# A change to a kernel

A Trainium2 kernel in Tile. Each change is traced through the code before it is run; then its result is given, and at the end why.

## The inputs

From the reference program:

~~~python
D_MODEL = 1024
BATCH = 1
SEQ = 128
DEPTH = 1
DEC_BATCH = 1
DEC_SEQ = 1024
PAST_LEN = 128
GRID_W = 64
MLA_HEADS = 8
Q_LORA = 384
KV_LORA = 256
QK_NOPE = 64
QK_ROPE = 32
V_DIM = 64
QK_SCALE = (QK_NOPE + QK_ROPE) ** -0.5
QBLK = 128
ROPE_BASE = 10000.0
HG_HEADS = 8
HG_DK = 64
HG_DV = 64
CHUNK = 16
D_FF = 2816
EPS = 1e-6
N_MOD = 9
MLA_W = MLA_HEADS * V_DIM
HG_KW = HG_HEADS * HG_DK
HG_W = HG_HEADS * HG_DV
IN_SPLITS = (Q_LORA, KV_LORA, QK_ROPE, HG_KW, HG_KW, HG_KW, HG_W, HG_W, D_MODEL, D_MODEL)
D_IN = Q_LORA + KV_LORA + QK_ROPE + 3 * HG_KW + 2 * HG_W + 2 * D_MODEL
kernel_name = "hybrid_mla_hgrn2_prefix_dit_step"
_drawn_inputs = setup_inputs
def setup_inputs(seed: int = 0) -> dict:
    key = jax.random.key(seed)
    ks = list(jax.random.split(key, 32))
    D = D_MODEL
    def nrm(shape, s=1.0):
        return s * jax.random.normal(ks.pop(), shape, jnp.float32)
    def gain(shape):
        return 1.0 + nrm(shape, 0.1)
    return {
        "x_prompt": nrm((BATCH, SEQ, D)),
        "x_sample": nrm((DEC_BATCH, DEC_SEQ, D)),
        "cache_ckv": nrm((DEC_BATCH, DEPTH, PAST_LEN, KV_LORA)),
        "cache_krope": nrm((DEC_BATCH, DEPTH, PAST_LEN, QK_ROPE)),
        "state_hgrn": nrm((DEC_BATCH, DEPTH, 2, HG_HEADS, HG_DK, HG_DV), 0.5),
        "c": nrm((DEC_BATCH, D)),
        "c_ctx": nrm((D,)),
        "w_ada": nrm((DEPTH, D, N_MOD * D), 0.5 * D ** -0.5),
        "b_ada": nrm((DEPTH, N_MOD * D), 0.01),
        "norm_g": gain((DEPTH, 3, D)),
        "ffn1_w1": nrm((DEPTH, D, D_FF), D ** -0.5),
        "ffn1_w3": nrm((DEPTH, D, D_FF), D ** -0.5),
        "ffn1_w2": nrm((DEPTH, D_FF, D), D_FF ** -0.5),
        "ffn2_w1": nrm((DEPTH, D, D_FF), D ** -0.5),
        "ffn2_w3": nrm((DEPTH, D, D_FF), D ** -0.5),
        "ffn2_w2": nrm((DEPTH, D_FF, D), D_FF ** -0.5),
        "w_in": nrm((DEPTH, D, D_IN), D ** -0.5),
        "q_norm_g": gain((DEPTH, Q_LORA)),
        "w_qb": nrm((DEPTH, Q_LORA, MLA_HEADS * (QK_NOPE + QK_ROPE)), Q_LORA ** -0.5),
        "kv_norm_g": gain((DEPTH, KV_LORA)),
        "w_kvb": nrm((DEPTH, KV_LORA, MLA_HEADS * (QK_NOPE + V_DIM)), KV_LORA ** -0.5),
        "w_up_attn": nrm((DEPTH, MLA_W, D), MLA_W ** -0.5),
        "hg_gamma": nrm((2, DEPTH + 1, HG_KW), 0.5),
        "hg_norm_g": gain((DEPTH, HG_DV)),
        "w_up_rec": nrm((DEPTH, HG_W, D), HG_W ** -0.5),
        "w_out": nrm((DEPTH, D, D), D ** -0.5),
        "final_g": gain((D,)),
    }
def setup_inputs(seed=0):
    import zlib
    import numpy as np
    out = dict(_drawn_inputs(seed))
    spreads = {}
    factors = {'cache_ckv': 8.0,
     'cache_krope': 8.0,
     'state_hgrn': 8.0,
     'b_ada': 2.716,
     'q_norm_g': 8.0,
     'w_qb': 2.747,
     'hg_norm_g': 5.551}
    for name, (base, spread) in spreads.items():
        noise = np.random.default_rng([zlib.crc32(name.encode()), seed]).standard_normal(out[name].shape)
        drawn = base * np.exp(spread * noise) if base else spread * noise
        out[name] = __import__('jax').numpy.asarray(drawn.astype(out[name].dtype))
    for name, factor in factors.items():
        out[name] = (out[name] * factor).astype(out[name].dtype)
    return out
~~~

## The kernel

This version passes the check below. Parts that the changes do not touch are left out, as marked.

~~~python
from contextlib import ExitStack
from functools import partial
from itertools import chain, islice
import concourse.bass as bass
import concourse.tile as tile
from concourse import mybir
from concourse.bass import ts
F32 = mybir.dt.float32
F32R = mybir.dt.float32r
BF16 = mybir.dt.bfloat16
U8 = mybir.dt.uint8
AF = mybir.ActivationFunctionType
# ... lines 13 to 16 left out
P = 128
D = 1024
KT = D // P
TL = 1024
TC = 128
T = TL + TC
# ... lines 23 to 27 left out
ORDER = (2, 0, 1)
# ... lines 29 to 35 left out
QW = T // 4
QUARTERS = [(q * QW, (q + 1) * QW) for q in range(4)]
QS = 3, 0, 1, 2
QORDER = [QUARTERS[q] for q in QS]
# ... lines 40 to 42 left out
GROUPS = (3, 2), (7, 3), (13, 3)
# ... lines 44 to 47 left out
    lo, hi = span(c)
# ... lines 49 to 56 left out
def drain(g, other):
    while True:
        try:
            next(g)
        except StopIteration as e:
            return e.value
        next(other, None)
def weave(gens):
    gens = list(gens)
    while gens:
        for g in list(gens):
            try:
                yield next(g)
            except StopIteration:
                gens.remove(g)
REC = (QUARTERS[1][0], QUARTERS[2][1])
class Trunk:
    def __init__(self, tc, a, o):
        self.tc, self.nc, self.a, self.o = tc, tc.nc, a, o
    def run(self):
        self.part, self.mode, self.chunks, self.bg = {}, "ffn1", ORDER, iter(())
        nc, tc, a = self.nc, self.tc, self.a
        with ExitStack() as st:
            self.cp = st.enter_context(tc.tile_pool(name="cp", bufs=1))
            self.wp = st.enter_context(tc.tile_pool(name="wp", bufs=1))
            self.tp = st.enter_context(tc.tile_pool(name="tp", bufs=27))
            self.dp = st.enter_context(tc.tile_pool(name="dp", bufs=1, space=DRAM))
            self.consts()
            self.xs = self.dp.tile([KT, P, T], F32, name="xs")
            self.modt = self.cp.tile([P, 9, KT, 2], F32, name="modt")
            self.gs = self.cp.tile([P, 3, KT, 2], F32, name="gs")
            with ExitStack() as s1:
# ... lines 89 to 95 stand in the diff
                self.ffn_pools(s1)
                self.merge()
                self.ffn_fast(1, 8, 3)
    def start(self):
        nc, a, pp, fp = self.nc, self.a, self.pp, self.fp
        pin = self.tc.keep_in_program_order
        sc = fp.tile([P, KT, 32], F32, name="sc")
        nc.vector.memset(sc, 0.0)
        pin(nc.scalar.activation(sc[:, :, 0:2], self.cc, AF.Silu))
        sel = fp.tile([P, 2, 2], F32, name="sel")
        iv = self.ident.rearrange("p (v h r) -> p v h r", v=2, h=2)
        nc.vector.tensor_add(sel, iv[:, :, 0, 0:2], iv[:, :, 1, 0:2])
        b1 = fp.tile([P, KT], F32, name="b1")
        nc.vector.tensor_scalar(b1, self.bada[:, 1], 1.0, None, ALU.add)
        raw = [self.wp.tile([P, KT, P], F32, tag="raw", bufs=2, name="raw") for _ in range(2)]
        self.x = [self.tt(F32, f"x{k}") for k in range(KT)]
        self.new_rs()
        self.alloc_b(0)
        wa = {}
        def load(what):
            for c in what:
                if c in "ab":
                    j = "ab".index(c)
                    pin(nc.sync.dma_start(raw[j], a["w13"][0, 0, j]))
                elif c == "w":
                    k = len(wa)
                    wa[k] = [self.wide("wada")[:, :D].rearrange("p (k n) -> p k n", k=KT) for _ in range(2)]
                    for v in range(2):
                        pin(nc.sync.dma_start(wa[k][v], a["w_a01"][k, v]))
                else:
                    k = int(c)
                    pin(nc.sync.dma_start(self.x[k][:, :T], a["xT"][k]))
# ... lines 128 to 156 left out
        def square(k, v, n):
            c = ts(v, n)
            sq = self.rs[:, c] if k == 0 else self.half("sq")[:, :n]
            pin(nc.scalar.activation(sq, self.x[k][:, c], AF.Square))
            return c, sq
        def add(c, sq):
            pin(nc.vector.tensor_add(self.rs[:, c], self.rs[:, c], sq))
        def unit(j, q, k):
            (wh, wl), (xh, xl), n = ws[j], self.B[q][k // 4], cols[q]
            term = wh[:, k], wl[:, k], xh[:, k % 4, :n], xl[:, k % 4, :n]
            self.mm3(ps[j, q], [term], start=k == 0, stop=k == KT - 1, pin=pin)
        var = {}
        def stat(c):
            p = pp.tile([P, CW], F32, tag="ps1", bufs=1, name="nps")
            pin(nc.tensor.matmul(p, self.ones, self.rs[:, ts(c, CW)], start=True, stop=True))
            var[c] = self.half("var")[:, :CW]
            pin(nc.scalar.copy(var[c], p))
        def root(c):
            r, v = self.rs[:, ts(c, CW)], var[c]
# ... lines 176 to 181 left out
        def next_raw(j):
            t = self.wp.tile([P, KT, P], F32, tag="raw", bufs=2, name="raw")
# ... lines 184 to 186 left out
        def gate(q):
            t = self.gated[q] = self.slim("sl")
            pin(nc.vector.tensor_mul(t, ps[0, q][:, :QW], self.rs[:, slice(*QUARTERS[q])]))
        self.lnexp()
        load("wa0wb1w2w")
        ws, homes = [], ("up", "dn", "up", "dn", "up", "dn", "st")
        cols = {q: QW + 2 * (q == QS[0]) for q in QS}
        units = [(j, q) for q in QS for j in range(2)][:7]
        ps = {u: self.bank(t, "ps", cols[u[1]]) for u, t in zip(units, homes)}
        vectors(0, sums(0))
        for k in range(KT):
# ... lines 198 to 203 left out
            sq = [square(k, c, CW) for c in ORDER] if last else [square(k, v, 2 * QW) for v in range(2)]
            if k and not last:
                row = sums(k + 1)
            if k:
                for v in sq:
                    add(*v)
            order = sorted(units) if k == 0 else units
            for n, (j, q) in enumerate(order):
# ... lines 212 to 218 left out
                if last and 2 < n < 6:
                    stat(ORDER[n - 3])
                    if n == 5:
                        w1 = self.hl(next_raw(0), [P, KT, P], nc.vector, pin)
                    root(ORDER[n - 3])
# ... lines 224 to 231 left out
        ps[1, QS[-1]] = self.bank("ps1", "ps")
# ... lines 233 to 236 left out
    def new_rs(self):
        self.rs = self.tt(F32, "rs")
    def tt(self, dt, name):
        return self.tp.tile([P, TW], dt, tag="T", name=name)
    def consts(self):
# ... lines 242 to 248 left out
        self.ones = cp.tile([P, P], F32, name="ones")
        nc.vector.memset(self.ones, 1.0 / D)
# ... lines 251 to 253 left out
        self.ng = self.vec[:, 72:96].rearrange("p (m k) -> p m k", m=3)
        self.fg = self.vec[:, 96:104]
        self.qg = self.vec[:, 104:107]
        self.kg = self.vec[:, 107:109]
        self.hg = self.vec[:, 109:110]
        g0, g1 = self.vec[:, 110:118], self.vec[:, 118:126]
        mx = cp.tile([P, 8], F32, name="lbmx")
        e0 = cp.tile([P, 8], F32, name="lbe0")
        e1 = cp.tile([P, 8], F32, name="lbe1")
        nc.vector.tensor_tensor(mx, g0, g1, ALU.max)
        nc.vector.tensor_sub(e0, g0, mx)
        nc.vector.tensor_sub(e1, g1, mx)
        nc.scalar.activation(e0, e0, AF.Exp)
        nc.scalar.activation(e1, e1, AF.Exp)
        nc.vector.tensor_add(mx, e0, e1)
        nc.vector.reciprocal(mx, mx)
        self.lb = cp.tile([P, 8], F32, name="lb")
        self.lb1 = cp.tile([P, 8], F32, name="lb1")
        nc.vector.tensor_mul(self.lb, e0, mx)
        nc.vector.tensor_scalar(self.lb1, self.lb, -1.0, 1.0, ALU.mult, ALU.add)
        nc.vector.tensor_scalar(self.lb, self.lb, LB_MIN, None, ALU.max)
    def ffn_pools(self, st):
        tc = self.tc
        self.st = "st", 1
        self.nt, self.hfb = (("hf", 3), 3) if self.mode == "ffn1" else (("sl", 4), 3)
        self.fp = st.enter_context(tc.tile_pool(name="fp", bufs=1, reuse_waits="tile"))
        self.pp = st.enter_context(tc.tile_pool(name="pp", bufs=1, space=PSUM, reuse_waits="tile"))
    def hl(self, raw, shape, eng=None, pin=lambda i: i, home=None):
        if home == "half":
            wh, wl = [[self.half(n, F32R)[:, : D // 2] for _ in range(2)] for n in ("wxh", "wxl")]
            for v in range(2):
                src = raw[:, 0, ts(v, D // 2)]
# ... lines 286 to 293 stand in the diff
                self.nc.vector.tensor_sub(wl[:, k], raw[:, k], wh[:, k])
            return wh, wl
        if home == "low":
            wh, wl = [self.wp.tile(shape, F32R, tag=t, bufs=3, name=t) for t in ("wh", "wl")]
            self.nc.scalar.copy(wh, raw)
            n = shape[1] // 2
            for v in range(2):
                k = ts(v, n)
                self.nc.vector.tensor_sub(wl[:, k], raw[:, k], wh[:, k])
            return wh, wl
        if home:
            wh, wl = [home(n)[:, :D].rearrange("p (o d) -> p o d", o=1) for n in ("wxh", "wxl")]
        else:
            wh = self.wp.tile(shape, F32R, tag="wh", bufs=3, name="wh")
            wl = self.wp.tile(shape, F32R, tag="wl", bufs=3, name="wl")
        pin(self.nc.scalar.copy(wh, raw))
        pin((eng or self.nc.gpsimd).tensor_sub(wl, raw, wh))
        return wh, wl
    def load_w(self, src, kt, m, pin=lambda i: i, home=None):
        raw = self.wp.tile([P, kt, m], F32, tag="raw", bufs=2, name="raw")
        pin(self.nc.sync.dma_start(raw, src))
        return self.hl(raw, [P, kt, m], None, pin, home)
    def ada_sum(self, ms, cb, w2, small):
        nc, a = self.nc, self.a
        HD = D // 2
        acc = small("adac")[:, : 32 * len(ms)].rearrange("p (m h k s) -> p m h k s", m=len(ms), h=2, k=KT)
        junk = small("junk").bitcast(BF16)[:, :HD]
        w2 = w2("wada")
        ws = [w2[:, :HD], w2[:, HD : 2 * HD]]
        units = [(h, i, k) for h in range(2) for i in range(len(ms)) for k in range(KT)]
        def load(n):
            h, i, k = units[n]
            nc.sync.dma_start(ws[n % 2], a["w_aT"][ms[i] - 2, k, :, ts(h, HD)])
        cs = None
        for n, (h, i, k) in enumerate(units):
# ... lines 329 to 340 left out
            for s in range(2):
                o = acc[:, i, h, k, s : s + 1]
# ... lines 343 to 347 left out
            if h and k == KT - 1:
                nc.vector.tensor_add(acc[:, i, 0], acc[:, i, 0], acc[:, i, 1])
                b = self.bada[:, ms[i]].unsqueeze(2).to_broadcast([P, KT, 2])
                nc.vector.tensor_tensor(self.modt[:, ms[i]], acc[:, i, 0], b, ALU.add)
# ... lines 352 to 362 left out
                self.ng[:, m // 3].unsqueeze(2).to_broadcast([P, KT, 2]),
                ALU.add,
                ALU.mult,
            )
    def alloc_h(self):
        hl = [(self.tt(F32R, f"xh{k}"), self.tt(F32R, f"xl{k}")) for k in range(KT)]
        self.xh, self.xl = zip(*hl)
    def behind(self, ins, *first):
        for f in first:
            self.tc.add_manual_dep(
                ins.ins,
                f.ins.name,
                mybir.DependencyInfo(mybir.DependencyClass.NoSync, mybir.DependencyReason.DATA),
                reason="function table",
            )
        return ins
    def lnexp(self):
        return self.tc.keep_in_program_order(self.nc.scalar.preload_act_table_set("natural_log_exp_and_others"))
    def rstd(self, r, ps, w=CW, out=None, pin=lambda i: i):
        nc = self.nc
        n = QW if self.mode == "ffn2" else CW
        if w > n:
            t = self.half("rt")[:, :w]
        else:
            t = self.fp.tile([P, n], F32, tag="hf", bufs=self.hfb, name="rt")[:, :w]
        pin(nc.scalar.activation(r, ps, AF.Ln, bias=self.epst))
        pin(nc.scalar.activation(r, r, AF.Exp, scale=-0.5))
        nc.vector.scalar_tensor_tensor(t, ps, EPS, r, ALU.add, ALU.mult)
        nc.vector.scalar_tensor_tensor(t, t, -0.5, r, ALU.mult, ALU.mult)
        nc.vector.scalar_tensor_tensor(r if out is None else out, t, 1.5, r, ALU.add, ALU.mult)
    def stat(self, c, k):
        nc = self.nc
# ... lines 395 to 407 stand in the diff
        cs = slice(lo, hi)
        rs = self.rs[:, cs]
        if self.mode != "mix":
            rs = self.bank("ps1", "rsp", hi - lo)
        last, tail = self.mode == "mix", i == 2 and c == QORDER[-1]
        if last:
            with self.tc.high_priority(offset=600):
                self.stat_end(c, rs)
        else:
            self.stat_end(c, rs)
        yield
        for k in range(KT):
            if tail:
                t = self.half("xn")[:, : hi - lo]
            else:
                t = self.fp.tile([P, hi - lo], F32, tag=self.nt[0], bufs=self.nt[1], name="xn")
            if last:
                for a, b, s in segs(c):
                    v, th, tl = t[:, a - lo : b - lo], self.xh[k][:, a:b], self.xl[k][:, a:b]
                    g, sh = self.gs[:, i, k, s : s + 1], self.modt[:, 3 * i, k, s : s + 1]
                    rv = rs[:, a - lo : b - lo]
                    nc.vector.scalar_tensor_tensor(v, self.x[k][:, a:b], g, rv, ALU.mult, ALU.mult)
                    nc.scalar.activation(th, v, AF.Identity, bias=sh)
                    nc.vector.scalar_tensor_tensor(tl, v, sh, th, ALU.add, ALU.subtract)
                yield
                continue
            nc.vector.tensor_mul(t, self.x[k][:, cs], rs)
            for a, b, s in segs(c):
                v = t[:, a - lo : b - lo]
                g, sh = self.gs[:, i, k, s : s + 1], self.modt[:, 3 * i, k, s : s + 1]
                nc.scalar.activation(v, v, AF.Identity, scale=g, bias=sh)
            if i == 2:
                q, r, j = self.place(c)
                nc.sync.dma_start(self.hd[r, k % 4][:, 2 * (k // 4) + j], t)
                th, tl = [v[:, k % 4] for v in self.B[q][k // 4]]
            else:
                th, tl = self.xh[k][:, cs], self.xl[k][:, cs]
            nc.scalar.copy(th, t)
            (nc.vector if tail else nc.gpsimd).tensor_sub(tl, t, th)
            yield
    def place(self, c):
        q = c[0] // QW
        r = int(q in PAIRS[1])
        return q, r, PAIRS[r].index(q)
    def stat_end(self, c, out=None):
        if c == self.chunks[0]:
            self.lnexp()
# ... lines 455 to 462 stand in the diff
            g = self.gs[:, 0, k, s : s + 1]
            xv = self.x[k][:, lo:hi]
            hv, lv = [t[:, k % 4, lo - q * QW : hi - q * QW] for t in self.B[q][k // 4]]
            pin(nc.scalar.activation(hv, xv, AF.Identity, scale=g))
            pin(nc.vector.scalar_tensor_tensor(lv, xv, g, hv, ALU.mult, ALU.subtract))
    def mm3(self, ps, terms, start=True, stop=True, pin=lambda i: i):
        nc = self.nc
        n = len(terms)
# ... lines 471 to 477 stand in the diff
            try:
                next(g)
            except StopIteration as e:
                return e.value
    def dense_g(self, w, c, tag, bufs, m=P):
        wh, wl = w
        ps = self.pp.tile([m, CW], F32, tag=tag, bufs=bufs, name=tag)
        cs = slice(c * CW, (c + 1) * CW)
        terms = [(wh[:, k], wl[:, k], self.xh[k][:, cs], self.xl[k][:, cs]) for k in range(KT)]
        self.mm3(ps, terms[:4], stop=False)
        yield
        self.mm3(ps, terms[4:], start=False)
        return ps
    def down(self, ws, hs, gm, c, m, tag="dn", bufs=3):
        nc = self.nc
        lo, hi = span(c)
        cs = slice(lo, hi)
        ps = self.pp.tile([P, hi - lo], F32, tag=tag, bufs=bufs, name=tag)
        self.mm3(ps, [(wh, wl, hh[:, cs], hl[:, cs]) for (wh, wl), (hh, hl) in zip(ws, hs)])
        for a, b, s in segs(c):
            nc.vector.scalar_tensor_tensor(
                self.x[m][:, a:b],
                ps[:, a - lo : b - lo],
                self.modt[:, gm, m, s : s + 1],
                self.x[m][:, a:b],
                ALU.mult,
                ALU.add,
            )
    def down_group(self, w2, fs, hs, gm, ws=None):
        ws = ws or [self.load_w(w2[f], 1, D) for f in fs]
        for m in range(KT):
            for c in self.chunks:
# ... lines 510 to 513 left out
    def down_last(self, w2, fs, hs, gm, nxt, early={}):
# ... lines 515 to 518 left out
        ws = [early.get(i) or self.load_w(w2[fs[i]], 1, D, home=spare if i == 3 else None) for i in o]
# ... lines 520 to 528 left out
        tail = iter(())
        for c in self.chunks:
            cs = slice(*span(c))
            for m in range(KT):
# ... lines 533 to 535 left out
                if m:
                    next(tail, None)
            for _ in tail:
                pass
            tail = self.norm(c, nxt)
        self.tail = tail
    def down_final(self, ws, hs, gm):
        nc, pin = self.nc, self.tc.keep_in_program_order
        self.lnexp()
        fin = iter(())
        for lo, hi in FINAL:
            n, first, last = hi - lo, (lo, hi) == FINAL[0], (lo, hi) == FINAL[-1]
            steps = (0, 0, 1, 0, 1, 2, 2, 0) if last else (0, 0, 1, 1, 2, 2, 2, 2)
            acc = self.rs[:, lo:hi]
# ... lines 550 to 557 left out
            for m in range(KT):
# ... lines 559 to 573 left out
                sq = self.half("sq")[:, :n] if m else acc
                pin(nc.scalar.activation(sq, xv, AF.Square))
                if last and m > 3:
                    pend.append(sq)
                    if m == 4:
                        stat = self.pp.tile([P, n], F32, tag="up", bufs=3, name="nps")
                        pin(nc.tensor.matmul(stat, self.ones, acc, start=True, stop=False))
                elif m:
                    pin((nc.gpsimd if first else nc.vector).tensor_add(acc, acc, sq))
                if m > 5 and pend:
                    pin(nc.tensor.matmul(stat, self.ones, pend.pop(0), start=False, stop=False))
# ... lines 585 to 587 left out
            if last:
                for i, sq in enumerate(pend):
                    pin(nc.tensor.matmul(stat, self.ones, sq, start=False, stop=i == len(pend) - 1))
                own = self.final(lo, hi, pin, stat)
                next(own)
                for _ in range(3):
                    next(fin)
                next(own)
                for _ in chain(fin, own):
# ... lines 597 to 599 left out
    def final(self, lo, hi, pin, ps=None):
        nc, n = self.nc, hi - lo
        r = self.rs[:, lo:hi]
        if ps is None:
            ps = self.pp.tile([P, n], F32, tag="st", bufs=1, name="nps")
            pin(nc.tensor.matmul(ps, self.ones, r, start=True, stop=True))
        pin(nc.scalar.activation(r, ps, AF.Ln, bias=self.epst))
        pin(nc.scalar.activation(r, r, AF.Exp, scale=-0.5))
# ... lines 608 to 625 left out
        nc.vector.memset(self.onesb, 0.0)
        nc.vector.memset(self.onesb[0:64, 0:64], 1.0 / 64)
        nc.vector.memset(self.onesb[64:128, 64:128], 1.0 / 64)
        self.onesq = cp.tile([P, P], F32, name="onesq")
        nc.vector.memset(self.onesq, 1.0 / 384)
        self.onesk = cp.tile([P, P], F32, name="onesk")
        nc.vector.memset(self.onesk, 1.0 / 256)
    def mixer(self):
        nc, tc = self.nc, self.tc
        dram = lambda n, sh: self.dp.tile(sh, F32, name=n)
        self.sg = dram("sgates", [2, KT, P, T])
        self.orec = dram("orec", [4, 2, P, T])
        self.oat = dram("oat", [4, P, T])
        self.ahead = dram("ahead", [KT, P, REC[1] - REC[0]])
        self.wrec = dram("wrec", [KT // 2, 2, P, KT * P])
        with ExitStack() as st:
            self.fp = st.enter_context(tc.tile_pool(name="hp", bufs=1, reuse_waits="tile"))
            self.pp = st.enter_context(tc.tile_pool(name="pp", bufs=1, space=PSUM, reuse_waits="tile"))
            self.st, self.nt, self.hfb = ("sm", 3), ("t", 3), 2
            self.hgrn()
        with ExitStack() as st:
            self.kp = self.fp = st.enter_context(tc.tile_pool(name="kp", bufs=1, reuse_waits="tile"))
            self.pp = st.enter_context(tc.tile_pool(name="pp", bufs=1, space=PSUM, reuse_waits="tile"))
            self.attn()
    def proj(self, w, c, m=P):
        return self.dense(w, c, "mm", self.mmb, m)
    def proj_g(self, w, c):
        return self.dense_g(w, c, "mm", self.mmb)
    def sigm(self, ps):
        s = self.fp.tile([P, CW], F32, tag="sg", bufs=3, name="sg")
        self.sigs.append(self.behind(self.nc.scalar.activation(s, ps, AF.Sigmoid), *self.roots[-6:]))
        return s
    def proj_f(self, i, h, out):
# ... lines 659 to 667 stand in the diff
                    fs[r, lo + o : hi + o], s[r], AF.Identity, scale=self.lb1[r, h : h + 1], bias=self.lb[r, h : h + 1]
                )
            out["nf"] = out.get("nf", 0) + 1
            yield
    def proj_q(self, i, out):
        q = out["q"] = self.tt(F32, "q")
        w = self.load_w(self.a["w_in"][i], KT, P, home="pieces" if i == 2 else "low")
        for c in ORDER:
            ps = yield from self.proj_g(w, c)
            s = self.sigm(ps)
            with self.tc.high_priority(offset=150):
                self.nc.vector.tensor_mul(q[:, c * CW : (c + 1) * CW], ps, s)
            out["nq"] = out.get("nq", 0) + 1
            yield
    def proj_v(self, i, out):
        nc = self.nc
        V = out["V"] = self.tt(F32, "V")
        w = self.load_w(self.a["w_in"][i], KT, P, home="pieces" if i == 3 else "low")
        for c in ORDER:
            ps = yield from self.proj_g(w, c)
            t = self.fp.tile([P, CW], F32, tag="t", bufs=3, name="t")
            nc.scalar.copy(t, ps)
            self.later.append(partial(self.turn_v, out, c, t))
            yield
    def turn_v(self, out, c, t):
        pt = self.pp.tile([P, CW], F32, tag="sm", bufs=3, name="vt")
        for j in range(3):
            self.nc.tensor.transpose(pt[:, ts(j, P)], t[:, ts(j, P)], self.ident)
        self.nc.scalar.copy(out["V"][:, c * CW : (c + 1) * CW], pt)
        out["nv"] = out.get("nv", 0) + 1
    def group(self, *steps):
        for s in steps:
            if s is not None:
                next(s, None)
        later, self.later = self.later, []
        for f in later:
            f()
    def norm_gate(self, pair):
# ... lines 706 to 708 left out
        sq = self.tt(F32, "osq")[:, :T]
        nc.scalar.activation(sq, oT[:, :T], AF.Square)
        held = pair["held"] = []
        def norm():
            table = self.behind(self.lnexp(), *self.sigs[-12:])
            for b in ORDER:
                self.rec_norm(b, oT, sq, table)
# ... lines 716 to 718 left out
        self.later.append(norm)
# ... lines 720 to 724 left out
    def proj_gate(self, i, p, pair):
# ... lines 726 to 728 left out
        oT, held = pair["o"], pair["held"]
        w = self.load_w(self.a["w_in"][i], KT, P, home="low")
        def put(cs, s):
            nc.gpsimd.tensor_mul(s, oT[:, cs], s)
            hi = self.fp.tile([P, CW], F32R, tag="t", bufs=3, name="ohi")
            nc.scalar.copy(hi, s)
            lo = s.bitcast(F32R)
            nc.gpsimd.tensor_sub(lo, s, hi)
            for v, t in enumerate((hi, lo)):
                nc.sync.dma_start(self.orec[p, v][:, cs], t.bitcast(F32))
        for c in ORDER:
            ps = yield from self.proj_g(w, c)
            s = self.sigm(ps)
            with self.tc.high_priority(offset=150):
                nc.vector.tensor_mul(s, ps, s)
            f = partial(put, slice(c * CW, (c + 1) * CW), s)
            if "normed" in pair:
                f()
            else:
                held.append(f)
            yield
    def proj_sg(self, j):
        w = self.load_w(self.a["w_in"][20 + j], KT, P, home="low")
        for c in ORDER:
            s = self.sigm((yield from self.proj_g(w, c)))
            self.nc.sync.dma_start(self.sg[j // KT, j % KT][:, c * CW : (c + 1) * CW], s)
            yield
    def hgrn(self):
        nc, pin = self.nc, self.tc.keep_in_program_order
        self.mmb = 2
        for tag, n in (("lv", 3), ("sm", 3), ("mm", 2)):
            self.pp.tile([P, 512], F32, tag=tag, bufs=n, name=tag)
        f32 = lambda n, sh: self.fp.tile(sh, F32, name=n)
        A, B = slice(0, 64), slice(64, P)
        self.kr = {m: f32(f"kr{m}", [P, CW]) for m in (8, 16, 32, 64)}
# ... lines 764 to 770 stand in the diff
        def feed(h):
            p = h // 2
            r = [self.proj_f(5 * p + h % 2, h, heads[h])]
            if h % 2 == 0:
                r += [self.proj_q(5 * p + 2, pairs[p]), self.proj_v(5 * p + 3, pairs[p])]
            return r
        def scan_of(h):
            p = h // 2
            if h % 2 == 0:
                pairs[p]["o"] = self.tt(F32, "oT")
            d = heads[h]
            d["pair"] = pairs[p]
            d["h"], d["QP"], d["As"] = h, self.tt(F32, "QP"), {}
            d["Gall"] = self.fp.tile([P, 9], F32, tag="Gall", bufs=2, name="Gall")
            return d
        def work_of(h):
            p = h // 2
            work = feed(h + 1) if h + 1 < H else []
            if h and h % 2 == 0:
                work = work + [sgs.pop(), self.beside(sgs.pop(), pairs[p - 1])]
                work += [self.proj_gate(5 * p - 1, p - 1, pairs[p - 1])]
            while len(work) < 4 - (h == 3) + (h == H - 1):
                work.append(sgs.pop())
# ... lines 794 to 801 stand in the diff
                    pin(nc.vector.memset(t[:, :, 3:4], 1.0))
                d = scan_of(0)
                pre = self.scan_pre(d, ORDER[0])
            if i == 13:
                for t in self.A1 + [self.A2] + list(self.kr.values()):
                    pin(nc.vector.memset(t, 0.0))
            next(pre, None)
        for _ in pre:
            pass
        self.group()
        work = chain.from_iterable(map(work_of, range(H)))
        old = cur = out = last = None
        for p in range(H * NCH + 1):
            h, n = divmod(p, NCH)
            old, cur, pre = cur, None, iter(())
            if h < H:
                cur = self.scan_lev(d, ORDER[n])
            if p + 1 < H * NCH:
                h1, n1 = divmod(p + 1, NCH)
                while min(heads[h1].get("nf", 0), pairs[h1 // 2].get("nq", 0)) <= n1:
                    next(work)
                if n1 == 0:
                    last, d = d, scan_of(h1)
                pre = self.scan_pre(d, ORDER[n1])
            def slots(k):
                for _ in range(k):
                    next(work, None)
                    next(pre, None)
            self.group(old, cur)
            slots(3)
            self.group(old, cur, old, out)
            slots(2 + p % 2)
# ... lines 834 to 851 left out
    def split_up(self, p):
        nc = self.nc
        raw = self.wp.tile([P, KT, P], F32, tag="raw", bufs=2, name="raw")
        for i in range(2):
            nc.sync.dma_start(raw[:, 4 * i : 4 * i + 4], self.a["w_up"][2 * p + i][:, 4:8])
        for i, w in enumerate(self.hl(raw, [P, KT, P], home="low")):
            nc.sync.dma_start(self.wrec[p, i], w.rearrange("p k m -> p (k m)").bitcast(F32))
    def load_up(self, p):
        r = []
        for i, tag in enumerate(("wh", "wl")):
            w = self.wp.tile([P, KT, P], F32R, tag=tag, bufs=3, name=tag)
# ... lines 863 to 865 left out
    def tmp(self, n, bufs=1, sh=(P, CW)):
        return self.fp.tile(list(sh), F32, tag=n, bufs=bufs, name=n)
    def scan_pre(self, d, b):
        nc = self.nc
        fs, q, QP, hh = d["f"], d["pair"]["q"], d["QP"], d["h"] % 2
        A, B = slice(0, 64), slice(64, P)
        c0 = b * CW
        X, Y = self.XY
# ... lines 874 to 907 left out
        bc = lambda t, m: t.unsqueeze(2).to_broadcast([t.shape[0], t.shape[1], m])
# ... lines 909 to 913 left out
    def scan_lev(self, d, b):
        nc = self.nc
        QP, hh, Gall = d["QP"], d["h"] % 2, d["Gall"]
        A, B = slice(0, 64), slice(64, P)
        c0 = b * CW
        tmp = self.tmp
        if b == ORDER[0]:
            d["dS"] = self.fp.tile([P, 9, 64], F32, tag="dS", bufs=2, name="dS")
            S = d["S"] = self.fp.tile([P, 8, 64], F32, tag="S", bufs=2, name="S")
# ... lines 923 to 925 left out
        A1, A2 = self.A1[self.cnt % 2], self.A2
        self.cnt += 1
        Kb, Qb, KE, Tm = d["pre"]
        Af = d["As"][b] = tmp("Af", 6, (P, 3, P))
        bc = lambda t, m: t.unsqueeze(2).to_broadcast([t.shape[0], t.shape[1], m])
# ... lines 931 to 944 left out
        for dst, mi, (_, ps) in zip((A1, A2), (0, 1), pair):
# ... lines 946 to 993 left out
        assert d["pair"]["nv"] > ORDER.index(b)
# ... lines 995 to 1000 left out
    def scan_out(self, d):
        nc = self.nc
        h, V, QP, Gall, S, dS = d["h"], d["pair"]["V"], d["QP"], d["Gall"], d["S"], d["dS"]
        A, B = slice(0, 64), slice(64, P)
# ... lines 1005 to 1026 left out
    def rec_norm(self, c, oT, sq, table):
        nc = self.nc
        cs = slice(c * CW, (c + 1) * CW)
        ps = self.pp.tile([P, CW], F32, tag="sm", bufs=3, name="ops")
        nc.tensor.matmul(ps, self.onesb, sq[:, cs], start=True, stop=True)
        self.rstd(sq[:, cs], ps, pin=lambda i: self.roots.append(self.behind(i, table)))
        nc.vector.scalar_tensor_tensor(oT[:, cs], oT[:, cs], self.hg, sq[:, cs], ALU.mult, ALU.mult)
    def attn(self):
# ... lines 1035 to 1038 left out
        self.behind(self.lnexp(), *self.sigs[-12:])
# ... lines 1040 to 1044 left out
        with tc.tile_pool(name="np", bufs=1, reuse_waits="tile") as self.fp:
# ... lines 1046 to 1068 left out
            def put_q(i, c, t):
                cs = slice(c * CW, (c + 1) * CW)
                nc.scalar.copy(qn[i][0][:, cs], t)
                eng = nc.vector if c == ORDER[-1] else nc.gpsimd
# ... lines 1073 to 1096 left out
            for i, _ in enumerate(self.keys(0, ck, ckc, KT_[0:2], ktc[0:2], kv[0], ("mm", 3))):
# ... lines 1098 to 1100 left out
        with tc.tile_pool(name="ap", bufs=1, reuse_waits="tile") as self.fp:
            self.heads(qn, ck, ckc, KT_, ktc, rope, kv[1], sums)
    def heads(self, qn, ck, ckc, KT_, ktc, rope, w0, sums):
# ... lines 1104 to 1121 left out
        mm = "mm", 3
        q0, q1 = [self.queries(h, qn, rope, Q[h], qc, mm) for h in range(2)]
# ... lines 1124 to 1162 left out
    def normed(self, i0, n, ones, gain, put):
        nc = self.nc
        ws = [self.load_w(self.a["w_in"][i0 + i], KT, P) for i in range(n)]
        def unit(c):
            tt = self.fp.tile([P, T], F32, tag="nt", bufs=2, name="nt")
            sq = self.fp.tile([P, 2, CW], F32, tag="nsq", bufs=2, name="nsq")
            for i in range(n):
# ... lines 1170 to 1172 left out
                nc.scalar.activation(sq[:, min(i, 1)], ps, AF.Square)
                if i:
                    nc.gpsimd.tensor_add(sq[:, 0], sq[:, 0], sq[:, 1])
            yield
            ps = self.pp.tile([P, CW], F32, tag="mx", bufs=2, name="nps")
            nc.tensor.matmul(ps, ones, sq[:, 0], start=True, stop=True)
            r = sq[:, 1]
            self.rstd(r, ps)
# ... lines 1181 to 1185 left out
        return [unit(c) for c in ORDER]
    def rope_key(self, rope, krs, krf, ktc):
        nc = self.nc
        A, R = slice(0, 64), slice(64, 96)
        raw = self.wp.tile([P, KT, 64], F32, tag="raw", bufs=2, name="raw")
        nc.sync.dma_start(raw, self.a["w_kr"])
        w = self.wp.tile([P, KT, P], F32R, tag="wh", bufs=3, name="wh")
        nc.scalar.copy(w[:, :, :64], raw)
        nc.gpsimd.tensor_sub(w[:, :, 64:], raw, w[:, :, :64])
        def unit(c):
            t = self.fp.tile([64, CW], F32, tag="krt", bufs=1, name="krt")
            cs = slice(c * CW, (c + 1) * CW)
            ps = self.pp.tile([P, CW], F32, tag="mm", bufs=self.mmb, name="mm")
            for k in range(KT):
                for i, x in enumerate((self.xh, self.xl)):
# ... lines 1201 to 1217 left out
        return [unit(c) for c in ORDER]
    def rec_half(self):
        nc, (lo, hi) = self.nc, REC
# ... lines 1221 to 1271 left out
    def load_up_all(self, m):
        nc, pin = self.nc, self.tc.keep_in_program_order
        wh, wl = [self.wp.tile([P, KT, P], F32R, tag=t, bufs=3, name=t) for t in ("wh", "wl")]
        raw = self.wp.tile([P, 4, P], F32, tag="raw", bufs=2, name="raw")
# ... lines 1276 to 1290 left out
    def load_kv(self, src):
        raw = self.wp.tile([P, 2, P], F32, tag="raw", bufs=2, name="raw")
        self.nc.sync.dma_start(raw, src)
        return raw, *self.hl(raw, [P, 2, P])
    def load_kv0(self):
        nc, a = self.nc, self.a
        kv = "p (v k m) -> p v k m"
        raw = self.wp.tile([P, 512], F32, tag="raw", bufs=2, name="rkv").rearrange(kv, v=2, k=2)
        for v, n in enumerate(("w_kn", "w_v")):
            nc.sync.dma_start(raw[:, v], a[n][0])
        t = self.wp.tile([P, 1024], F32R, tag="raw", bufs=2, name="wkv")
        wh, wl = [t[:, ts(i, 512)].rearrange(kv, v=2, k=2) for i in range(2)]
# ... lines 1303 to 1307 left out
        raw, wh, wl = w or self.load_kv(self.a["w_v"][p])
        Vc = self.fp.tile([P, P], F32, tag="vc", bufs=2, name="vc")
        ps = self.pp.tile([P, P], F32, tag=tag[0], bufs=tag[1], name="vps")
# ... lines 1311 to 1330 left out
        raw, wh, wl = w or self.load_kv(self.a["w_kn"][p])
# ... lines 1332 to 1341 left out
        ps = self.pp.tile([P, P], F32, tag=tag[0], bufs=tag[1], name="kps")
# ... lines 1343 to 1347 left out
    def queries(self, h, qn, rope, q, qcs, tag=("mx", 2)):
        nc = self.nc
        A, R = slice(0, 64), slice(64, 96)
        w = self.load_w(self.a["w_qb"][h], 3, P)
# ... lines 1352 to 1359 left out
        for c in ORDER:
# ... lines 1361 to 1397 left out
    def av(self):
# ... lines 1399 to 1402 left out
        wh, wl = v[:, 64 * o : 64 * o + P], v[:, 192 + 64 * o : 192 + 64 * o + P]
        nc.tensor.matmul(po, wh, eh, start=(t == 0), stop=False)
        nc.tensor.matmul(po, wl, eh, start=False, stop=False)
        nc.tensor.matmul(po, wh, el, start=False, stop=(t == 8))
        if t < 8:
            return
        A, B = (slice(0, 64), slice(64, P)) if o == 0 else (slice(64, P), slice(0, 64))
# ... lines 1410 to 1417 left out
    def block(self, h, j, q, kt, V):
# ... lines 1419 to 1423 left out
        for t in range(9):
            ks = ts(t, P)
            ps = self.pp.tile([P, 512], F32, tag="mm", bufs=self.mmb, name="sps")
# ... lines 1427 to 1443 left out
        ps = self.pp.tile([P, P], F32, tag="tr", bufs=1, name="sps")
        nc.tensor.matmul(ps, qc, ktc, start=True, stop=True)
# ... lines 1446 to 1448 left out
        nc.vector.tensor_reduce(nm, ps, AX.X, ALU.max, negate=True)
        nc.scalar.activation(Pt, ps, AF.Exp, bias=nm, accum_out=sums)
# ... lines 1451 to 1468 left out
    def bank(self, tag, name, n=QW):
        return self.pp.tile([P, n], F32, tag=tag, bufs=3 if tag in ("up", "dn") else 1, name=name)
    def merge(self):
# ... lines 1472 to 1475 left out
        pin = self.tc.keep_in_program_order
# ... lines 1477 to 1492 left out
        def up(m):
# ... lines 1494 to 1497 left out
            for n, c in enumerate(QORDER if m else first):
# ... lines 1499 to 1508 left out
                for i in (1, 0):
                    if i and mu:
                        ps = mu
                    else:
                        ps = self.bank("up", "ups")
# ... lines 1514 to 1523 left out
        for m in range(KT):
            if m % 2 and m < KT - 1 and len(pend) > 1:
                homes = None, partial(self.tt, F32R)
                ws = [self.load_w(wo[f], 1, D, home=home) for (f, _), home in zip(pend, homes)]
            elif m == KT - 1:
                early = {i: self.load_w(wo[pend[i][0]], 1, D, home=homes[i]) for i in range(2)}
            pend.append((m, up(m)))
# ... lines 1531 to 1536 left out
        self.chunks = ORDER
# ... lines 1538 to 1543 left out
    def whole(self):
        nc = self.nc
        for k in range(KT):
            t = self.wide("hx")
            nc.vector.tensor_mul(t, self.x[k][:, :T], self.rs[:, :T])
# ... lines 1549 to 1566 left out
    def sums(self):
        nc = self.nc
        self.X = [{}, {}]
        for r, (q0, q1) in enumerate(PAIRS):
            new = lambda n: self.wide(n, F32R) if r else self.tt(F32R, n)
            X = self.X[r]
# ... lines 1573 to 1583 left out
        for n, (r, k) in enumerate(steps):
            X = self.X[r]
            B = [v[:, j * QW : (j + 1) * QW] for v in t for j in range(2)]
# ... lines 1587 to 1604 left out
    def plain_block(self, l, f, ws, after):
# ... lines 1606 to 1611 left out
        for j, q in order:
# ... lines 1613 to 1616 left out
            else:
                ps = self.bank("up", "ps", n)
                for h in range(2):
                    xh, xl = self.B[q][h]
                    terms = [(wh[:, 4 * h + k], wl[:, 4 * h + k], xh[:, k, :n], xl[:, k, :n]) for k in range(4)]
# ... lines 1622 to 1629 left out
            if j == 0:
# ... lines 1631 to 1633 left out
                else:
                    if not early:
                        nc.vector.tensor_mul(s[q], ps[:, :QW], self.rs[:, slice(*QUARTERS[q])])
# ... lines 1637 to 1641 left out
            else:
                if l:
                    nc.vector.tensor_mul(s[q], ps, s[q])
                else:
                    t = self.fp.tile([P, CW], F32, tag="hf", bufs=self.hfb, name="hf")[:, :QW]
                    nc.vector.tensor_mul(t, ps[:, :QW], self.rs[:, slice(*QUARTERS[q])])
# ... lines 1648 to 1655 left out
    def fast_ops(self, l, fs):
        nc = self.nc
        raws, n = [None, None], 0
        def load(f, i):
            t = raws[i] = self.wp.tile([P, 2, 512], F32, tag="raw", bufs=2, name="raw")
# ... lines 1661 to 1666 left out
        for j, f in enumerate(fs):
# ... lines 1668 to 1675 left out
            for i in PRODUCTS:
# ... lines 1677 to 1680 left out
                t = self.wp.tile([P, 2, 512], F32R, tag=("wh", "wl")[n % 2], bufs=3, name="wo")
# ... lines 1682 to 1688 left out
    def fast_block(self, f, r):
# ... lines 1690 to 1694 left out
        tags = {1: "up", 6: ("st", "ps1")[r], 7: "dn", 5: ("up", "dn")[r]}
        banks = {}
        for i in PRODUCTS:
            wh, wl = yield
            home = {2: 1, 4: 7, 3: 5}.get(i, i)
            if home == i:
                banks[i] = self.bank(tags[i], f"b{i}")
            ps = banks[home]
            xh, xl = X[i]
            for k in range(4):
                for v, (w, x) in enumerate(((wh, xh), (wh, xl), (wl, xh))):
                    first = home == i and k == 0 and v == 0
                    last = k == 3 and v == 2
                    nc.tensor.matmul(ps, w[:, k], x[:, k, :QW], start=first, stop=last, skip_group_check=home != i)
# ... lines 1709 to 1772 left out
    def down_ops(self, w2):
# ... lines 1774 to 1778 left out
        def load(u, key):
# ... lines 1780 to 1783 left out
            own = g == len(GROUPS) - 1 and m > 0
            part = lambda t, h: t[:, : h * n * P].rearrange("p (h k d) -> p h k d", h=h, k=n)
            if key in (1, 5, 3):
                if own:
                    return
                t = part(self.fp.tile([P, CW], F32, tag="hf", bufs=self.hfb, name="wq"), 1)[:, 0]
# ... lines 1790 to 1795 left out
            elif key == 6:
                t = part(self.wp.tile([P, 1024], F32, tag="raw", bufs=2, name="raw"), 2)
                for v, kind in enumerate((2, 0)):
                    src = rows_of(f, n, 0, 4 * v + m)
                    if not own:
# ... lines 1801 to 1803 left out
            else:
                t = part(self.wide("wr"), 2)
# ... lines 1806 to 1811 left out
        for u, (g, n, m) in enumerate(units):
# ... lines 1813 to 1828 left out
            for i in PRODUCTS:
# ... lines 1830 to 1832 left out
                t = self.wp.tile([P, 2, 512], F32R, tag=("wh", "wl")[c % 2], bufs=3, name="wd")
# ... lines 1834 to 1863 left out
    def down_sweep(self, g, m, X, ops, made, gm, S, after):
# ... lines 1865 to 1878 left out
        for i in PRODUCTS:
            wh, wl = made.pop(0)
            for r, (q0, q1) in enumerate(PAIRS):
                home = {2: 1, 4: 7, 3: 5}.get(i, i)
                if home == i:
                    banks[i, r] = self.bank({1: "up", 6: ("st", "ps1")[r], 7: "dn", 5: ("up", "dn")[r]}[i], f"d{i}")
                ps = banks[home, r]
                for k in range(n):
                    x = X[i][k]
                    for v, (w, xv) in enumerate(((wh, x[:, 0, r]), (wh, x[:, 1, r]), (wl, x[:, 0, r]))):
                        start, stop = home == i and k == 0 and v == 0, k == n - 1 and v == 2
                        nc.tensor.matmul(ps, w[:, k], xv, start=start, stop=stop, skip_group_check=home != i)
# ... lines 1891 to 1909 left out
    def down_fast(self, w2, X, xg, ops, made, load_x, load_h, split_h, gm, nxt):
        S = [self.tt(F32, "su")[:, :T].rearrange("p (m n) -> p m n", m=4) for _ in range(2)]
# ... lines 1912 to 1914 left out
        for g, (f, n) in enumerate(GROUPS):
            new = {} if g else X
            last = g == len(GROUPS) - 1
            for m in range(KT // 2):
# ... lines 1919 to 1925 left out
                def after():
# ... lines 1927 to 1937 left out
                    elif last:
                        for _ in range((0, 0, 1, 2, 1, 1, 1)[k]):
                            self.folds.pop(0)()
                        if m == KT // 2 - 1:
# ... lines 1942 to 1945 left out
                            if k in (0, 2):
                                ws.append(self.load_w(w2[k // 2], 1, D, home=partial(self.tt, F32R)))
# ... lines 1948 to 1951 left out
            X = new
# ... lines 1953 to 1962 left out
    def ffn_fast(self, l, gm, nxt):
# ... lines 1964 to 1973 left out
        for f in range(plain):
            ws = self.pre[f] if l == 0 and f < 2 else [
                self.load_w(self.a["w13"][l, f, j], KT, P, home="low" if l and f else None) for j in range(2)
            ]
            if f == 2 - l:
                for _ in steps if l == 0 else self.tail:
# ... lines 1980 to 1984 left out
            def after():
                nonlocal n
                if l and f == 0:
                    next(self.tail, None)
# ... lines 1989 to 2031 left out
        def load_w2(f):
            return self.load_w(w2[f], 1, D, home=spare if f % 2 else None)
# ... lines 2034 to 2082 left out
        if l == 0:
            self.mixer_consts()
            self.bg = self.ada_sum((6, 7), lambda: self.bank("up", "cb", D // 2), partial(self.tt, F32), self.slim)
# ... lines 2086 to 2098 left out
def layout(inp):
    import numpy as np
    f = lambda n: np.asarray(inp[n])
    tiles = lambda w: np.ascontiguousarray(
        w.reshape(w.shape[0] // P, P, -1, P).transpose(2, 1, 0, 3)
# ... lines 2104 to 2129 left out
    wi = f("w_in")[0]
    o = np.cumsum([0, 384, 256, 32, 512, 512, 512, 512, 512, 1024, 1024])
    qc, kvc, kr, hq, hff, hfb, hi, hgt, ga, gr = [wi[:, o[i] : o[i + 1]] for i in range(10)]
# ... lines 2133 to 2138 left out
    a["w_in"] = tiles(np.concatenate(ws + [ga, gr, qc, kvc], 1))
# ... lines 2140 to 2173 left out
    same = lambda b: s // b == t // b
# ... lines 2175 to 2183 left out
def kernel(**inputs):
    import numpy as np
    import concourse.bacc as _bacc
    from concourse.bass_utils import run_bass_kernel_spmd
    nc = _bacc.Bacc("TRN2", target_bir_lowering=False, num_devices=1, dynamic_dma_scratch_size=1024)
    arrays = layout(inputs)
    a = {
        n: nc.dram_tensor(f"in_{n}", v.shape, mybir.dt.from_np(v.dtype), kind="ExternalInput").ap()
# ... lines 2192 to 2207 left out
~~~

## The check

Each version is built for the chip and then run in the instruction-level simulator with its race detector on. The run must end, and the outputs must be finite and agree with the reference within bounds. A version can fail by a data race, a semaphore race, a deadlock, NaN or inf, wrong values, a read of memory that it has not written, or a refusal by the build. The simulator fills memory that was never written with NaN and refuses most reads of bytes that still belong to an earlier tile. Tile gives a tile its slot at its first write; tiles of one tag take their slots in the order in which the code first writes them, while other ready work may be reordered; a deadlock over slots is found when the kernel is built.

## Change 1, to the kernel above

~~~diff
--- before.py
+++ after.py
@@ -89,7 +89,7 @@
                 self.ffn_pools(s1)
                 self.start()
                 self.ffn_fast(0, 2, 1)
-            self.mode = "mix"
+            self.mode, self.roots = "mix", []
             self.mixer()
             with ExitStack() as s1:
                 self.mode = "ffn2"
@@ -286,8 +286,11 @@
                 self.nc.scalar.copy(wh[v], src)
                 self.nc.gpsimd.tensor_sub(wl[v], src, wh[v])
             return wh, wl
-        if home == "pieces":
-            wh, wl = [self.wp.tile(shape, F32R, tag=t, bufs=3, name=t) for t in ("wh", "wl")]
+        if home in ("pieces", "own"):
+            if home == "own":
+                wh, wl = [self.tt(F32R, n)[:, : KT * P].rearrange("p (k m) -> p k m", k=KT) for n in ("fh", "fl")]
+            else:
+                wh, wl = [self.wp.tile(shape, F32R, tag=t, bufs=3, name=t) for t in ("wh", "wl")]
             for v in range(2):
                 k = slice(4 * v, 4 * v + 4)
                 self.nc.scalar.copy(wh[:, k], raw[:, k])
@@ -395,13 +398,14 @@
         lo, hi = span(c)
         cs, n = slice(lo, hi), hi - lo
         sq = self.fp.tile([P, n], F32, tag="hf", bufs=self.hfb, name="sq")
-        nc.scalar.activation(sq, self.x[k][:, cs], AF.Square)
-        if k == 0:
-            self.part[c] = self.bank("up", "acc", n)
-            nc.vector.tensor_copy(self.part[c], sq)
-        else:
-            acc = self.part[c]
-            nc.vector.tensor_add(self.rs[:, cs] if k == KT - 1 else acc, acc, sq)
+        with self.tc.high_priority(offset=200 * (c == ORDER[-1])):
+            nc.scalar.activation(sq, self.x[k][:, cs], AF.Square)
+            if k == 0:
+                self.part[c] = self.bank("up", "acc", n)
+                nc.vector.tensor_copy(self.part[c], sq)
+            else:
+                acc = self.part[c]
+                nc.vector.tensor_add(self.rs[:, cs] if k == KT - 1 else acc, acc, sq)
     def norm(self, c, i):
         nc = self.nc
         lo, hi = span(c)
@@ -455,8 +459,12 @@
         lo, hi = span(c)
         ps = self.pp.tile([P, hi - lo], F32, tag=self.st[0], bufs=self.st[1], name="nps")
         rs = self.rs[:, lo:hi]
-        self.nc.tensor.matmul(ps, self.ones, rs, start=True, stop=True)
-        self.rstd(rs, ps, hi - lo, out)
+        mm = self.nc.tensor.matmul(ps, self.ones, rs, start=True, stop=True)
+        if self.mode == "mix":
+            self.behind(mm, self.last_mm)
+            self.rstd(rs, ps, hi - lo, out, pin=lambda i: self.roots.append(i))
+        else:
+            self.rstd(rs, ps, hi - lo, out)
     def split(self, q, k, pin):
         nc = self.nc
         for lo, hi, s in segs(QUARTERS[q]):
@@ -471,7 +479,8 @@
         for i, (wh, wl, xh, xl) in enumerate(terms):
             pin(nc.tensor.matmul(ps, wh, xh, start=start and i == 0, stop=False))
             pin(nc.tensor.matmul(ps, wh, xl, start=False, stop=False))
-            pin(nc.tensor.matmul(ps, wl, xh, start=False, stop=stop and i == n - 1))
+            self.last_mm = nc.tensor.matmul(ps, wl, xh, start=False, stop=stop and i == n - 1)
+            pin(self.last_mm)
     def dense(self, w, c, tag, bufs, m=P):
         g = self.dense_g(w, c, tag, bufs, m)
         while True:
@@ -659,9 +668,12 @@
         nc = self.nc
         fs = out["f"] = self.tt(F32, "fs")
         nc.vector.memset(fs[64:P, 0:1], 1.0)
-        w = self.load_w(self.a["w_in"][i], KT, P, home="pieces" if h == 0 else "low")
+        w = self.load_w(self.a["w_in"][i], KT, P, home="own" if h == 0 else "low")
         for c in ORDER:
-            s = self.sigm((yield from self.proj_g(w, c)))
+            ps = yield from self.proj_g(w, c)
+            if h == 0 and c == ORDER[0]:
+                next(self.tail)
+            s = self.sigm(ps)
             lo, hi = c * CW, (c + 1) * CW
             for r, o in ((slice(0, 64), 0), (slice(64, P), 1)):
                 nc.scalar.activation(
@@ -764,7 +776,7 @@
         self.XY = [f32(n, [P, 48, 8]) for n in "XY"]
         self.A1 = [f32(f"A1_{i}", [P, 3, G]) for i in range(2)]
         self.A2 = f32("A2", [P, 3, G])
-        self.cnt, self.later, self.sigs, self.roots = 0, [], [], []
+        self.cnt, self.later, self.sigs = 0, [], []
         heads = [{} for _ in range(H)]
         pairs = [{} for _ in range(4)]
         sgs = [self.proj_sg(j) for j in range(2 * KT)]
@@ -794,8 +806,8 @@
             return chain(*work)
         pre = iter(())
         for i, _ in enumerate(weave(feed(0))):
-            if i < 12:
-                next(self.tail, None)
+            if 2 < i < 11:
+                next(self.tail)
             if i == 11:
                 assert next(self.tail, 1)
                 for t in self.XY:
~~~

### Trace

1. The hunks in order.
   - `run`: `self.roots` is created together with `mode = "mix"`, before `mixer()`.
   - `hl`: `"own"` takes `fh` and `fl` from `self.tt`, which is pool `tp`, tag `"T"`, bufs=27. The two halves are filled as for `"pieces"`.
   - `stat`: the same instructions move under `high_priority(offset=200 * (c == ORDER[-1]))`.
   - `stat_end`: in mode "mix" the stat matmul gets an edge behind `self.last_mm`, and the roots are recorded.
   - `mm3`: the last matmul of each term is stored in `self.last_mm`.
   - `proj_f`: h == 0 uses `home="own"`, and `next(self.tail)` comes after the first chunk's projection.
   - `hgrn`: `self.roots` is no longer reset there.
   - the feed loop: the tail is advanced for `2 < i < 11` in place of `i < 12`.

2. `self.roots`: is it read before it exists? Its readers and writers are `sigm`, `rec_norm` and the new branch of `stat_end`. The generator `self.tail = self.norm(c, nxt)` has not run a line by the end of `down_last`, and ffn1 uses the other branch. The assignment precedes `self.mixer()`. This closes.

3. `stat`: is any operand altered? `offset` is 0 for chunks 2 and 0 and 200 for chunk 1. The accumulator and `rs` slice are the same, on ScalarE and VectorE, which may both use PSUM. The data dependencies Square → copy/add → `rs` remain. Nothing wrong shows here.

4. The number of tail steps. In mode "mix", `norm` yields once after `stat_end` and once for each k in 0..7, nine yields in all. `next(self.tail)` in `proj_f` takes the first. The loop takes i = 3..10, eight steps, k = 0..7. At i = 11, `assert next(self.tail, 1)` resumes after k = 7, exhausts the generator and gets 1. None of the bare `next` calls meets the end, so the count closes.

5. When does the first step come? `weave(feed(0))` goes f, q, v in turn, and `dense_g` yields between its two halves. Trips i = 0, 1, 2 are the first halves (terms k = 0..3) of f, q and v for chunk 2. On the fourth resumption `proj_f` issues terms 4..7, `proj_g` returns, and `next(self.tail)` runs. At i = 3 the loop does norm step k = 0. The projections of chunk 2 read only columns of chunk 2, whose norm was drained in `down_last` by `for _ in tail`. The chunk 1 columns are complete at i = 10. The f generator has yields at i = 0, 3, 6, 9, 12, 15: it starts chunk 0 on the resumption at i = 6, after its post-chunk yield at i = 3, and starts chunk 1 on the one at i = 12. Reading `xh[k]` for chunk 1 therefore follows its write. This closes.

6. `last_mm` at the new edge. When `stat_end` runs there, the last call of `mm3` was the second half of `proj_f` for c = 2, whose last term is `(wh[:, 7], wl[:, 7], ...)`. Its final matmul is `matmul(ps, wl, xh, ...)`, so `last_mm` reads `fl`. The call `self.behind(mm, self.last_mm)` puts the chunk 1 statistics matmul after a reader of `fl`. Both are on TensorE. By itself the edge has no cycle: that projection needs nothing of chunk 1.

7. Slots of tag "T". Does `"own"` find room? Tiles live when `feed(0)` begins:
   - `self.x`: 8, one for each k in `range(KT)`. The pending chunk 1 norm still reads each in `scalar_tensor_tensor(v, self.x[k][:, a:b], g, rv, ...)`.
   - `xh`, `xl`: 16, from `alloc_h`. All have been written, since the norms of chunks 2 and 0 are drained and write `th, tl = self.xh[k][:, cs], self.xl[k][:, cs]`.
   - `rs`: 1, from `new_rs`. The pending `stat_end` reads it.
   
   That is 25 of 27, so 2 are free, once any ffn1 leftovers have been released.

8. First writes of new "T" tiles in code order: `nc.vector.memset(fs[64:P, 0:1], 1.0)` takes the 26th slot. `self.nc.scalar.copy(wh[:, k], raw[:, k])` on `fh` takes the 27th. The GpSimd or VectorE subtraction into `fl` needs a 28th. The earlier version had `wh`/`wl` in `wp`: `fs` and then `q` made 27, and `V` is first written in `turn_v`, called from `self.later` at a `group` call after the feed loop, by which time the tail had released `x`. That agrees with the constant 27 and with the earlier version passing.

9. Can any of the 25 be released before `fl` is written? `fs` and `fh` are live: `fh` is read by the same projection and `fs` by the scan. `xh` and `xl` are read by that projection and later ones. `x[0]` needs its chunk 1 read, which needs `rv = rs[...]` from `rstd`, which needs the stat matmul. `rs` needs the same and more. The stat matmul sits behind `last_mm` by step 6. `last_mm` reads `fl`. The circle is: `fl` waits for a slot; the slot waits for the norm of `x[0]`; the norm waits for the statistics; the statistics wait for a matmul over `fl`.

10. Could reordering or priority break it? `with self.tc.high_priority(offset=600)` around `stat_end` raises the priority but does not remove the explicit edge of `behind`. In the earlier version no such edge existed, and the tail's first step was taken at i = 0, with weights from the separate `wp` pool. `q` does not relieve the pressure either, as its first write comes still later.

11. Could `x` not be in tag "T" at that point? The listing creates `x` with `self.tt`, and `load_x` has its body left out, as do `alloc_h`'s call site and the `xs` store. A reload into another pool would change the total; the printed lines show none. This is the open uncertainty.

12. The remaining places. Shapes: `[:, : KT * P]` is 1024 columns of TW, which must hold at least T = 1152, and the rearrange gives [P, 8, 128], as `mm3` wants. The dtype F32R equals that of the old tiles. In `rstd`, `pin=lambda i: self.roots.append(i)` returns None, but the result is unused. `sigm` then orders the first Sigmoid behind the Ln and Exp of chunk 1. These need `rs` and the stat matmul, not the Sigmoid, so that edge alone makes no circle. The PSUM bank for `nps` comes from ("sm", 3) and is not held by the projection's `mm` banks.

13. Weighing. The counts of the tail, the names and the operands close. The slot total is 28 against 27, and the edge behind `last_mm` removes the only way to release one. Slots are assigned as the kernel is built, so the circle would be met there on every schedule, ahead of any numerical result. The forecast is a deadlock over the "T" slots, with the reservation of step 11.

Verdict before the run: it deadlocks (chance of passing: 27 in 100).

### Result

The version deadlocked.

~~~text
DeadlockException: Deadlock detected!
Tile fl_9120 (needed by I-9122, InstTensorTensor from kernel.py::297) is waiting for a slot of tag 'T' of pool 'tp' (bufs=27); all of that tag's slots are held by fh_9119, fs_9115, rs_8495, x0_6297, x1_6299, x2_6335, x3_6337, x4_6339, x5_6341, x6_6343, x7_6345, xh0_8524, xh1_8526, xh2_8528, xh3_8530, xh4_8532, xh5_8534, xh6_8536, xh7_8538, xl0_8525, xl1_8527, xl2_8529, xl3_8531, xl4_8533, xl5_8535, xl6_8537, xl7_8539.
Tile mm_9169 (needed by I-9170, InstMatmult from kernel.py::480) is waiting for a slot of tag 'mm' (without tag= or offset=, a tile's tag is its name) of pool 'pp' (bufs=2); all of that tag's slots are held by mm_9125, mm_9147.
Tile S_11223 (needed by I-11224, InstDMACopy from kernel.py::935) is waiting for a slot of tag 'S' (without tag= or offset=, a tile's tag is its name) of pool 'hp' (bufs=2); all of that tag's slots are held by S_10312, S_9495.
Tile raw_9928 (needed by I-9929, InstDMACopy from kernel.py::317) is waiting for a slot of tag 'raw' (without tag= or offset=, a tile's tag is its name) of pool 'wp' (bufs=2); all of that tag's slots are held by raw_9117, raw_9707.
Tile wh_9709 (needed by I-9711, InstTensorCopy from kernel.py::301) is waiting for a slot of tag 'wh' (without tag= or offset=, a tile's tag is its name) of pool 'wp' (bufs=3); all of that tag's slots are held by wh_9141, wh_9163, wh_9533.
If the tiles on a line above must be live at the same time, raise bufs= for their tag or give some of them another tag.
  line 2207, in kernel: with tile.TileContext(nc) as tc:
~~~

## Trying a fix

Steps 8 and 9 found it: fl_9120 is the 28th tile for bufs=27, behind fs_9115 and fh_9119. The repair must give fl the last slot; fs can wait for x0, so its memset goes after load_w. The mm, S, raw and wh lines likely follow.

~~~diff
--- before.py
+++ after.py
@@ -668,6 +668,6 @@
         nc = self.nc
         fs = out["f"] = self.tt(F32, "fs")
+        w = self.load_w(self.a["w_in"][i], KT, P, home="own" if h == 0 else "low")
         nc.vector.memset(fs[64:P, 0:1], 1.0)
-        w = self.load_w(self.a["w_in"][i], KT, P, home="own" if h == 0 else "low")
         for c in ORDER:
             ps = yield from self.proj_g(w, c)
~~~

With 25 tiles held, fh and fl make 27. The projection, the statistics and the norm of x0 then need no further T slot, and x0 releases one for fs; x1 and later tiles serve q and V. The memset still precedes every reader of fs. The risk is a second circle in the left-out scan lines, or through the t and sg tiles that wait on fs and q; the printed order shows none. Chance of passing: 82 in 100.

The patched version passed the check.

The pass confirms that `fh` and `fl` can take the last two slots and that no second circle lay behind the other four waits; the patched version was not run on a chip. The swap cures the fault and keeps the whole change. It gives up the early memset: `fs` now waits for a release. No `yield` stands between `fs = out["f"] = ...` and the memset, so every reader of `fs` still comes after the memset in the code, whatever the left-out lines of `scan_pre` hold. Another place to mend is `bufs=27`, if the memory has room.

## Why change 1 failed

Tiles of one tag get their slots at their first writes, in code order; the statement of the check gives this rule. A full tag is harmless while neither the work that frees a slot nor anything that work must come after, be it by an edge, by a data dependency or by a wait for a slot of this or another tag, needs one of the waiting tiles.

Before the change two things protected these lines: the first `proj_f` took its weights from the `wh` and `wl` tags of `wp`, and no edge put the statistics behind a projection. After the swap `fs` is the tile that waits, and no projection matmul reads it.

On a chip. The build stops while the instructions are being ordered, so no program exists and nothing reaches a chip.

The trace in hindsight. Steps 6 to 9 decided it, and they hold. Step 11's doubt, whether `x` sits in tag "T", is settled: `x0_6297` to `x7_6345` are listed there. Step 7's reservation about "ffn1 leftovers" is settled too, since none appears among the holders. Step 12's lesser checks of shapes and operands raised no second fault, and the patched version keeps those lines.

To carry over. When the work that frees a tag's slots comes, by a manual edge or by a data dependency, after work that needs new tiles of that tag, count the tag's first writes in code order: those new tiles, and every tile first written before them, must fit into the slots that are free without that release. A tile that can wait for the release belongs after them where they do not all fit.
